# A change to a kernel

A Trainium2 kernel in raw Bass for eight cores. Each change is traced through the code before it is run; then its result is given, and at the end why.

## The inputs

From the reference program:

~~~python
D_MODEL = 1024
BATCH = 4
SEQ = 4096
DEPTH = 1
D_PLE = 256
D_MIX = 2 * D_MODEL
D_SSM = D_MIX // 2
D_CONF = D_MIX - D_SSM
SSM_HEAD_DIM = 64
SSM_HEADS = D_SSM // SSM_HEAD_DIM
SSM_GROUPS = 2
SSM_HPG = SSM_HEADS // SSM_GROUPS
SSM_STATE = 128
SSM_CONV_K = 4
CHUNK = 128
CONF_K = 31
LN_EPS = 1e-5
RMS_EPS = 1e-5
COLS = (D_SSM,
        D_SSM,
        SSM_GROUPS * SSM_STATE,
        SSM_GROUPS * SSM_STATE,
        SSM_HEADS,
        2 * D_CONF,
        D_CONF)
D_IN_PROJ = sum(COLS)
SPLITS = tuple(int(s) for s in np.cumsum(COLS)[:-1])
DEEPNORM_ALPHA = (2.0 * DEPTH) ** 0.25
DEEPNORM_BETA = (8.0 * DEPTH) ** -0.25
def setup_inputs(seed: int = 0) -> dict:
    key = jax.random.key(seed)
    ks = jax.random.split(key, 26)
    nrm = jax.random.normal
    f32 = jnp.float32
    x = nrm(ks[0], (BATCH, SEQ, D_MODEL), f32)
    p = nrm(ks[1], (DEPTH, BATCH, SEQ, D_PLE), f32)
    ln_emb_g = 1.0 + 0.02 * nrm(ks[2], (D_MODEL,), f32)
    ln_emb_b = 0.02 * nrm(ks[3], (D_MODEL,), f32)
    w_in = nrm(ks[4], (DEPTH, D_MODEL, D_IN_PROJ), f32) * D_MODEL ** -0.5
    d_xbc = D_SSM + 2 * SSM_GROUPS * SSM_STATE
    ssm_conv_w = nrm(ks[5], (DEPTH, SSM_CONV_K, d_xbc), f32) * SSM_CONV_K ** -0.5
    ssm_conv_b = 0.02 * nrm(ks[6], (DEPTH, d_xbc), f32)
    dt0 = jnp.exp(jax.random.uniform(ks[7], (DEPTH, SSM_HEADS), f32, np.log(1e-3), np.log(1e-1)))
    dt_bias = dt0 + jnp.log(-jnp.expm1(-dt0))
    a_log = jnp.log(jax.random.uniform(ks[8], (DEPTH, SSM_HEADS), f32, 1.0, 16.0))
    d_skip = 1.0 + 0.1 * nrm(ks[9], (DEPTH, SSM_HEADS), f32)
    ssm_norm_g = 1.0 + 0.02 * nrm(ks[10], (DEPTH, D_SSM), f32)
    b_glu = 0.02 * nrm(ks[11], (DEPTH, 2 * D_CONF), f32)
    conf_conv_w = nrm(ks[12], (DEPTH, CONF_K, D_CONF), f32) * CONF_K ** -0.5
    conf_conv_b = 0.02 * nrm(ks[13], (DEPTH, D_CONF), f32)
    conf_ln_g = 1.0 + 0.02 * nrm(ks[14], (DEPTH, D_CONF), f32)
    conf_ln_b = 0.02 * nrm(ks[15], (DEPTH, D_CONF), f32)
    w_out = nrm(ks[16], (DEPTH, D_MIX, D_MODEL), f32) * (DEEPNORM_BETA * (2.0 / (D_MIX + D_MODEL)) ** 0.5)
    b_out = 0.02 * nrm(ks[17], (DEPTH, D_MODEL), f32)
    ln1_g = 1.0 + 0.02 * nrm(ks[18], (DEPTH, D_MODEL), f32)
    ln1_b = 0.02 * nrm(ks[19], (DEPTH, D_MODEL), f32)
    w_ple_gate = nrm(ks[20], (DEPTH, D_MODEL, D_MODEL), f32) * D_MODEL ** -0.5
    w_ple_proj = nrm(ks[21], (DEPTH, D_PLE, D_MODEL), f32) * (DEEPNORM_BETA * (2.0 / (D_PLE + D_MODEL)) ** 0.5)
    ln2_g = 1.0 + 0.02 * nrm(ks[22], (DEPTH, D_MODEL), f32)
    ln2_b = 0.02 * nrm(ks[23], (DEPTH, D_MODEL), f32)
    return {"x": x, "p": p, "ln_emb_g": ln_emb_g, "ln_emb_b": ln_emb_b, "w_in": w_in,
            "ssm_conv_w": ssm_conv_w, "ssm_conv_b": ssm_conv_b, "dt_bias": dt_bias,
            "a_log": a_log, "d_skip": d_skip, "ssm_norm_g": ssm_norm_g, "b_glu": b_glu,
            "conf_conv_w": conf_conv_w, "conf_conv_b": conf_conv_b, "conf_ln_g": conf_ln_g,
            "conf_ln_b": conf_ln_b, "w_out": w_out, "b_out": b_out, "ln1_g": ln1_g,
            "ln1_b": ln1_b, "w_ple_gate": w_ple_gate, "w_ple_proj": w_ple_proj,
            "ln2_g": ln2_g, "ln2_b": ln2_b}
~~~

## The kernel

This version passes the check below. Parts that the changes do not touch are left out, as marked.

~~~python
import numpy as np
from contextlib import ExitStack
import concourse.bass as bass
import concourse.mybir as mybir
from concourse.bass_utils import run_bass_kernel_spmd
F32 = mybir.dt.float32
BF16 = mybir.dt.bfloat16
I32 = mybir.dt.int32
AF = mybir.ActivationFunctionType
ALU = mybir.AluOpType
D_MODEL = 1024
SEQ = 4096
# ... lines 13 to 33 left out
def seed_rsqrt(e, ve, y, n):
    return e.tensor_scalar(out=y[:, 0:n].bitcast(I32), in0=ve[:, 0:n].bitcast(I32), scalar1=-0.5, scalar2=MAGIC, op0=ALU.mult,
                           op1=ALU.add)
def newton(e, tk, ve, y, tb, n):
    for it in range(2):
# ... lines 39 to 42 left out
        tk.mark(e.tensor_scalar(out=tb[:, 0:n], in0=tb[:, 0:n], scalar1=-0.5, scalar2=1.5, op0=ALU.mult, op1=ALU.add))
# ... lines 44 to 49 left out
def newton_stt(e, tk, ve, y, tb, n):
    for it in range(2):
# ... lines 52 to 55 left out
        last = e.scalar_tensor_tensor(out=y[:, 0:n], in0=tb[:, 0:n], scalar=1.5, in1=y[:, 0:n], op0=ALU.add, op1=ALU.mult)
# ... lines 57 to 79 left out
def phase_ssd(nc, g):
# ... lines 81 to 112 left out
    S = sb(nc, st, "S", [128, 1024], F32)
# ... lines 114 to 135 left out
    def N(name):
        return newsem(nc, sems, "A_" + name)
    const_ld, xin_ld = N("const_ld"), [N(f"xin_ld{j}") for j in range(6)]
    wx_ld, wb_ld, wc_ld, wdt_ld, wz_ld = [N(f"wx_ld{j}") for j in range(4)], N("wb_ld"), N("wc_ld"), N("wdt_ld"), N("wz_ld")
    ident, konst, dg4, dDk, rk, abc_ok, dh_ok = N("ident"), N("konst"), N("dg4"), N("dDk"), N("rk"), N("abc_ok"), N("dh_ok")
    st_ok, rs_ok, xn_ok, lnT, hT_ok, hal_cp = N("st_ok"), N("rs_ok"), N("xn_ok"), N("lnT"), N("hT_ok"), N("hal_cp")
    pj, raw_ok, conv, xc_ok, zd, gz_ok = N("pj"), N("raw_ok"), N("conv"), N("xc_ok"), N("zd"), N("gz_ok")
    dtr, v_ok, e_ok, adt_ok, cum, exi_ok, ex_ok = N("dtr"), N("v_ok"), N("e_ok"), N("adt_ok"), N("cum"), N("exi_ok"), N("ex_ok")
    dec_ok, wpre_ok, chl, chl_ok = N("dec_ok"), N("wpre_ok"), N("chl"), N("chl_ok")
    t3_ok, t3_st, L_ld, R_ld = N("t3_ok"), N("t3_st"), N("L_ld"), [N("R_ld0"), N("R_ld1")]
    xT, bT, xdt_ok, xdd_ok, btm_ok, cbm_ok = N("xT"), N("bT"), N("xdt_ok"), N("xdd_ok"), N("btm_ok"), N("cbm_ok")
    seg, lq_ok, mt_ok, yoff, yo_ev, yd, yt_ok = N("seg"), N("lq_ok"), N("mt_ok"), N("yoff"), N("yo_ev"), N("yd"), N("yt_ok")
    snew, sdec, sadd, sbf_ok = N("snew"), N("sdec"), N("sadd"), N("sbf_ok")
    ytg, ss_ok, rms_ok, yn_ok, ynT, ys_ok, ys_st = N("ytg"), N("ss_ok"), N("rms_ok"), N("yn_ok"), N("ynT"), N("ys_ok"), [N("ys_st0"), N("ys_st1")]
    yn_last = N("yn_last")
    gb, ga, hb, sg_ok, s1_ok, u_ok, u_st = N("gb"), N("ga"), N("hb"), N("sg_ok"), N("s1_ok"), N("u_ok"), [N("u_st0"), N("u_st1")]
    sgh_ok, uh_ok, uh_st = N("sgh_ok"), N("uh_ok"), [N("uh_st0"), N("uh_st1")]
    tkd, tkp, tka = Tick(N("dve_chain")), Tick(N("pool_chain")), Tick(N("act_chain"))
# ... lines 154 to 246 left out
    def pool(e):
# ... lines 248 to 257 left out
        e.tensor_copy(out=g.identb[:, :], in_=g.identf[:, :]).then_inc(ident, 1)
# ... lines 259 to 312 left out
        e.tensor_scalar(out=NEGM[:, :, :], in0=U[:, :].unsqueeze(1).to_broadcast([128, 4, 128]), scalar1=30000.0, scalar2=-30000.0,
                        op0=ALU.mult, op1=ALU.add).then_inc(rk, 1)
# ... lines 315 to 330 left out
        for s in range(5, 9):
            if s == 5:
# ... lines 333 to 336 left out
                tkp.mark(e.tensor_tensor(out=d32, in0=g.identf[:, 0:32], in1=g.identf[:, 32:64], op=ALU.add))
                tkp.wait(e)
                tkp.mark(e.tensor_tensor(out=d32, in0=d32, in1=g.identf[:, 64:96], op=ALU.add))
                tkp.wait(e)
                tkp.mark(e.tensor_tensor(out=d32, in0=d32, in1=g.identf[:, 96:128], op=ALU.add))
# ... lines 342 to 346 left out
            for h in range(2):
# ... lines 348 to 385 left out
                tkp.mark(e.tensor_scalar(out=rve[:, :], in0=ss[pr % 2][:, :], scalar1=1.0 / 512.0, scalar2=RMS_EPS,
                                         op0=ALU.mult, op1=ALU.add))
# ... lines 388 to 403 left out
    def dve(e):
# ... lines 405 to 414 left out
        def hT_evac(r):
# ... lines 416 to 423 left out
            for k in range(8):
                ins = e.tensor_scalar(out=g.hT[:, q % 4, k, (r % 2) * 256:(r % 2) * 256 + 256].rearrange("p (a t) -> p a t", a=2),
                                      in0=src[:, :, k, :], scalar1=g.g0fm[:, k:k + 1], scalar2=g.b0fm[:, k:k + 1],
                                      op0=ALU.mult, op1=ALU.add)
            ins.then_inc(hT_ok, 1)
        def raw_ev(n):
# ... lines 430 to 438 left out
            elif m < 10 or q > 4:
# ... lines 440 to 449 left out
        def soft_a(src, n, c0):
            k = n // 16
            tkd.wait(e)
            tkd.mark(e.tensor_tensor(out=v3(v_[:, 0:n], k), in0=v3(src, k), in1=dtb[:, :].unsqueeze(1).to_broadcast([128, k, 16]),
                                     op=ALU.add))
# ... lines 455 to 458 left out
        def soft_b1(n):
# ... lines 460 to 467 left out
            tkd.mark(e.tensor_scalar(out=p_[:, 0:n], in0=w_[:, 0:n], scalar1=1.0 / 11.0, scalar2=1.0 / 9.0,
                                     op0=ALU.mult, op1=ALU.add))
# ... lines 470 to 478 left out
        def soft_b4(dst, n):
# ... lines 480 to 484 left out
            tkd.mark(e.scalar_tensor_tensor(out=dst[:, 0:n], in0=p_[:, 0:n], scalar=2.0, in1=v_[:, 0:n], op0=ALU.mult,
                                            op1=ALU.add))
# ... lines 487 to 516 left out
        def xdd_pre(c):
# ... lines 518 to 520 left out
            e.tensor_tensor(out=v3(xdd[c % 2][:, :]), in0=v3(g.psb(2)[:, :]), in1=bc(wpre[:, c * 16:(c + 1) * 16], 64),
                            op=ALU.mult).then_inc(xdd_ok, 1)
        def xdt_ev(c):
# ... lines 524 to 529 left out
            e.tensor_tensor(out=v3(xdt[c % 2][:, :]), in0=v3(g.psb(2)[:, :]),
                            in1=bc(dtq[q % 2][:, (c % 4) * 16:(c % 4) * 16 + 16], 64), op=ALU.mult).then_inc(xdt_ok, 1)
        def bcb_ev(c):
# ... lines 533 to 537 left out
            tkd.mark(e.tensor_copy(out=B_tm[c % 2][:, :], in_=g.psb(3)[:, 0:256]))
# ... lines 539 to 563 left out
        def yd_add(c):
            mi = c - 16
            for gg in range(2):
# ... lines 567 to 569 left out
                e.tensor_tensor(out=yt[c % 2][:, sl], in0=yt[c % 2][:, sl], in1=g.PS[6 + gg][:, :],
                                op=ALU.add).then_inc(yt_ok, 1)
        def s_add(c):
            mi = c - 16
            e.wait_ge(sdec, mi + 1)
            for gg in range(2):
                e.wait_ge(snew, 32 + 2 * mi + gg + 1)
                sl = slice(gg * 512, (gg + 1) * 512)
                e.tensor_tensor(out=S[:, sl], in0=S[:, sl], in1=g.PS[4 + gg][:, :], op=ALU.add).then_inc(sadd, 1)
        def glu(i):
# ... lines 580 to 589 left out
            e.scalar_tensor_tensor(out=u_fm[i % 2], in0=g.PS[1][:, :].rearrange("p (t f) -> p f t", f=4), scalar=g.bga[:, i:i + 1],
                                   in1=sgA.rearrange("p (t f) -> p f t", f=4), op0=ALU.add, op1=ALU.mult).then_inc(u_ok, 1)
        def halo_glu(i):
# ... lines 593 to 597 left out
            tkd.mark(e.scalar_tensor_tensor(out=sgh, in0=g.PS[3][:, 416:448], scalar=g.bga[:, i:i + 1], in1=sgh, op0=ALU.add,
# ... lines 599 to 615 left out
        for n in range(NB):
# ... lines 617 to 633 left out
            if n == 17:
# ... lines 635 to 637 left out
                for d in (1, 2, 4, 8):
                    tkd.wait(e)
                    ins = e.tensor_tensor(out=p_[:, 0:256 - 16 * d], in0=p_[:, 0:256 - 16 * d], in1=p_[:, 16 * d:256], op=ALU.add)
# ... lines 641 to 733 left out
        tkd.mark(e.tensor_scalar(out=rve[:, :], in0=ss[1][:, :], scalar1=1.0 / 512.0, scalar2=RMS_EPS, op0=ALU.mult, op1=ALU.add))
# ... lines 735 to 746 left out
    def act(e):
# ... lines 748 to 784 left out
        def btm(c):
# ... lines 786 to 788 left out
            e.activation(out=B_tm[c % 2][:, :], in_=g.psb(3)[:, 0:256], func=AF.Copy).then_inc(btm_ok, 1)
# ... lines 790 to 798 left out
        def sbf(mi):
# ... lines 800 to 802 left out
            e.activation(out=Sbf[:, :], in_=S[:, :], func=AF.Copy).then_inc(sbf_ok, 1)
# ... lines 804 to 814 left out
        def ys_ev(c):
# ... lines 816 to 819 left out
            e.activation(out=ysT[c % 2][:, :, :], in_=g.psb(2)[:, :].rearrange("p (a b) -> p a b", a=8),
                         func=AF.Copy).then_inc(ys_ok, 1)
# ... lines 822 to 929 left out
        for gg in range(2):
            ins = e.activation(out=yn[0][:, gg * 512:(gg + 1) * 512], in_=yt[0][:, gg * 512:(gg + 1) * 512], func=AF.Copy,
# ... lines 932 to 936 left out
    def pe(e):
        cnt = {"z": 0}
        def ln_T(r):
# ... lines 940 to 942 left out
            for a in range(2):
                for k in range(8):
                    ins = e.transpose(out=g.psb(4 + a)[:, k * 128:(k + 1) * 128], in_=xn[r % 2][:, a, k * 128:(k + 1) * 128],
                                      identity=g.identb[:, :])
# ... lines 947 to 999 left out
        def x_T(c):
            q, j = c // 4, c % 4
            for ct in range(8):
                ins = e.transpose(out=g.psb(2)[:, ct * 128:(ct + 1) * 128], in_=XC(q)[:, ct, j * 128:(j + 1) * 128],
                                  identity=g.identb[:, :])
            ins.then_inc(xT, 1)
        def b_T(c):
            q, j = c // 4, c % 4
            for b in range(2):
                ins = e.transpose(out=g.psb(3)[:, b * 128:(b + 1) * 128], in_=XC(q)[:, 8 + b, j * 128:(j + 1) * 128],
                                  identity=g.identb[:, :])
# ... lines 1011 to 1036 left out
        def segm(c, qq):
# ... lines 1038 to 1049 left out
            e.matmul(g.PS[4 + n % 2][:, :], lhsT=g.identb[:, :], rhs=NEGM[:, :, :].rearrange("p a b -> p (a b)"), start=True,
# ... lines 1051 to 1092 left out
        def yn_T(c):
# ... lines 1094 to 1101 left out
            for ct in range(8):
                ins = e.transpose(out=g.psb(2)[:, ct * 128:(ct + 1) * 128], in_=yn[c % 2][:, ct * 128:(ct + 1) * 128],
                                  identity=g.identb[:, :])
# ... lines 1105 to 1224 left out
                    if h == 0:
                        dt_raw(s)
                    else:
                        cums(s)
                segm(c1, 2)
                segm(c1, 3)
                if c0 >= 18:
                    yn_T(c0 - 1)
                if P:
                    convo(b)
                y_off(c0)
                if P:
                    z_unit(s, *zo[0])
                    convo(b + 1)
                y_diag(c0)
                if P:
                    z_unit(s, *zo[1])
                    convo(b + 2)
                if s == 8:
                    glu(3 * h + 1)
                if c0 < 31:
                    s_new(c0)
                if s == 8:
                    glu(3 * h + 2)
                if P:
                    proj(b + 3)
                    cnt["raw"] = b + 4
                    z_unit(s, *zo[2])
                    convo(b + 3)
                y_off(c1)
                if P:
                    proj(b + 4)
                    cnt["raw"] = b + 5
                y_diag(c1)
                if P:
                    convo(b + 4)
                    z_unit(s, *zo[3])
                if c1 < 31:
                    s_new(c1)
                if P:
                    proj(b + 5)
                    cnt["raw"] = b + 6
                    convo(b + 5)
        glu(6)
        glu(7)
        yn_T(30)
        yn_T(31)
    with nc.Block() as block:
        block.sync(sp)
        block.gpsimd(pool)
        block.vector(dve)
        block.scalar(act)
        block.tensor(pe)
    end_phase(nc, sems)
    st.close()
def phase_conf(nc, g):
    st = ExitStack()
    sems = []
    Wb, Wa = g.W1, g.W2
    Wcg = sb(nc, st, "Wcg", [128, 8, 1024], BF16)
    W31 = sb(nc, st, "W31", [128, 32, 8, 32, 4], BF16)
    W0 = sb(nc, st, "W0", [128, 32, 32, 2], BF16)
    ut = g.ut
    cvo = sb(nc, st, "cvo", [128, 4, 1024], F32)
    nn = [sb(nc, st, f"nn{j}", [128, 1024], F32) for j in range(2)]
    u_fm = [sb(nc, st, f"u_fm{j}", [128, 4, 128], BF16) for j in range(2)]
    sg = g.xq[:, :, :].rearrange("p a b -> p (a b)")[:, 4352:5376].bitcast(F32)
    gy = [sb(nc, st, f"gy{j}", [128, 1024], BF16) for j in range(2)]
    CB, CG, CL = (sb(nc, st, n, [128, 1024], F32) for n in ("CB", "CG", "CL"))
    bga, bgb = g.bga, g.bgb
    bst = [sb(nc, st, f"bstB{j}", [128, 2, 6], F32) for j in range(4)]
    mv = sb(nc, st, "mvB", [128, 4, 2], F32)
    ve, tb = sb(nc, st, "veB", [128, 4], F32), sb(nc, st, "tbB", [128, 4], F32)
    lr, ln = sb(nc, st, "lrB", [128, 4], F32), sb(nc, st, "lnB", [128, 4], F32)
    def N(name):
        return newsem(nc, sems, "B_" + name)
    cb_ld, bc_ld = N("cb_ld"), N("bc_ld")
    wg_ld = [N(f"wg_ld{j}") for j in range(2)]
    w31_d = N("w31_d")
    gb, ga, sg_ok, u_ok, u_st = N("gb"), N("ga"), N("sg_ok"), N("u_ok"), [N("u_st0"), N("u_st1")]
# ... lines 1305 to 1310 stand in the diff
    def sp(e):
        def store_u(qq, i):
            P = 8 * (qq - 1) + i
            e.wait_ge(u_ok, P + 1)
            e.dma_start(out=g.U_d[:, i * 128:(i + 1) * 128, 8 + 128 * qq:136 + 128 * qq].rearrange("f c t -> c f t"),
                        in_=u_fm[P % 2][:, :, :]).then_inc(u_st[P % 2], 16)
        def load_u(qq, h):
            for j in range(2):
                e.wait_ge(u_st[j], 16 * (4 * (qq - 1) + 2 * h + 2))
            e.wait_ge(cv, 8 * (qq - 1) + 4 * h + 4)
            for f in range(4):
                e.dma_start(out=ut[f * 32:(f + 1) * 32, 16 * h:16 * h + 16, :],
                            in_=g.U_d[f, h * 512:(h + 1) * 512, 128 * qq:128 * qq + 136].rearrange("(b c) t -> c b t", c=32)
                            ).then_inc(ut_ld[h], 16)
        e.dma_start(out=CB[:, :], in_=g.cbbc_d[:, :]).then_inc(cb_ld, 16)
        for q in range(3):
            for i in range(4):
                store_u(q + 1, i)
                if q == 0 and i == 0:
                    for t_, d_ in ((CG, g.cgbc_d), (CL, g.clbc_d)):
                        e.dma_start(out=t_[:, :], in_=d_[:, :]).then_inc(bc_ld, 16)
            load_u(q + 1, 0)
            for i in range(4, 8):
                store_u(q + 1, i)
            load_u(q + 1, 1)
    def w31_part(e, blk):
        e.tensor_tensor(out=W31[:, blk, :, :, :],
                        in0=g.taps[:, blk, 4:36].rearrange("p (j s) -> p j s", s=4).unsqueeze(2).to_broadcast([128, 8, 32, 4]),
                        in1=g.d32x[:, :, :].unsqueeze(1).to_broadcast([128, 8, 32, 4]), op=ALU.mult).then_inc(w31_d, 1)
    def pool(e):
        e.wait_ge(cv, 1)
        for j in range(2):
            e.dma_start(out=Wcg[:, :, j * 512:(j + 1) * 512],
                        in_=g.w_in[:, 4624 + j * 512:5136 + j * 512].rearrange("(k p) n -> p k n", p=128)).then_inc(wg_ld[j], 16)
        e.wait_ge(bc_ld, 32)
        def beta(n):
            x = nn[n % 2]
            e.wait_ge(ng_ok, n + 1)
            e.tensor_tensor(out=x[:, :], in0=x[:, :], in1=CL[:, :], op=ALU.add).then_inc(nb_ok, 1)
        for q in range(4):
            if q == 3:
                e.wait_ge(gb, 24)
                e.wait_ge(ga, 24)
# ... lines 1354 to 1367 stand in the diff
            e.wait_ge(sg_ok, P + 1)
            if P > 0:
                e.wait_ge(u_ok, P)
            tkd.mark(e.tensor_scalar_add(out=sg[:, :], in0=g.PS[2 * (P % 2)][:, :], scalar1=1.0))
            tkd.wait(e)
            e.wait_ge(ga, P + 1)
            if P >= 2:
                e.wait_ge(u_st[P % 2], 16 * (P // 2))
            e.scalar_tensor_tensor(out=u_fm[P % 2][:, :, :], in0=g.PS[2 * (P % 2) + 1][:, :].rearrange("p (t f) -> p f t", f=4),
                                   scalar=bga[:, i:i + 1], in1=sg[:, :].rearrange("p (t f) -> p f t", f=4), op0=ALU.add,
                                   op1=ALU.mult).then_inc(u_ok, 1)
        def conv_ev(q, gI):
            G = 8 * q + gI
            e.wait_ge(cv, G + 1)
            if q > 0 and gI == 0:
                e.wait_ge(nr_ok, 4 * q)
            e.tensor_tensor(out=cvo[:, :, gI * 128:(gI + 1) * 128].rearrange("p s (b c) -> p b s c", c=32),
                            in0=g.PS[4 + G % 2][:, :].rearrange("p (b c s) -> p b s c", b=4, s=4),
                            in1=CB[:, gI * 128:(gI + 1) * 128].rearrange("p (b c) -> p b c", c=32).unsqueeze(2).to_broadcast([128, 4, 4, 32]),
                            op=ALU.add).then_inc(cv_ok, 1)
        def half_stats(q, psi, c):
            e.wait_ge(cv_ok, 8 * q + 4 * c + 4)
            if q > 0:
                e.wait_ge(rs_ok, q)
            tkd.mark(e.bn_stats(out=bst[psi][:, c, :], in_=cvo[:, 3 - psi, c * 512:(c + 1) * 512]))
        def conv_stats(q, gI):
            conv_ev(q, gI)
            if gI >= 4:
                half_stats(q, gI - 4, 0)
        def stats(q):
            for psi in range(4):
                half_stats(q, psi, 1)
            tkd.wait(e)
            for psi in range(4):
                tkd.mark(e.bn_aggr(out=mv[:, psi, :], in_=bst[psi][:, :, :]))
            tkd.wait(e)
            if q > 0:
                e.wait_ge(nr_ok, 4 * q)
            tkd.mark(e.tensor_scalar_add(out=ve[:, :], in0=mv[:, :, 1], scalar1=LN_EPS))
            tkd.wait(e)
            tkd.mark(seed_rsqrt(e, ve, lr, 4))
            tkd.wait(e)
            tkd.mark(newton_stt(e, tkd, ve, lr, tb, 4))
            tkd.wait(e)
            e.scalar_tensor_tensor(out=ln[:, :], in0=mv[:, :, 0], scalar=-1.0, in1=lr[:, :], op0=ALU.mult,
                                   op1=ALU.mult).then_inc(rs_ok, 1)
# ... lines 1414 to 1419 stand in the diff
                        in1=g.d32x[:, :, 0:2].unsqueeze(1).to_broadcast([128, 32, 32, 2]), op=ALU.mult).then_inc(w31_d, 1)
        def part(gI):
            for blk in range(4 * gI, 4 * gI + 4):
                w31_part(e, blk)
        part(0)
        for i in range(4):
            glu(1, i)
            for gI in (2 * i, 2 * i + 1):
                if gI < 7:
                    part(gI + 1)
                if gI == 0:
                    e.wait_ge(cb_ld, 16)
                conv_stats(0, gI)
        for q in range(4):
            if q > 0:
                for i in range(4):
                    conv_stats(q, 2 * i)
                    if q < 3:
# ... lines 1438 to 1455 stand in the diff
            e.wait_ge(gb, P + 1)
            e.activation(out=g.PS[2 * (P % 2)][:, :], in_=g.PS[2 * (P % 2)][:, :], func=AF.Tanh, bias=bgb[:, i:i + 1],
                         scale=0.5).then_inc(sg_ok, 1)
# ... lines 1459 to 1465 stand in the diff
        def silu_g(n, h):
            e.wait_ge(gt, 2 * n + h + 1)
            if n >= 2 and h == 0:
# ... lines 1469 to 1475 stand in the diff
            e.wait_ge(yT, n + 1)
            e.activation(out=tokens(q, psi), in_=g.psb(7)[:, :].rearrange("p (a b) -> p a b", a=8), func=AF.Copy).then_inc(yc_ok, 1)
        for q in range(4):
            for i in range(4):
                if q < 3:
# ... lines 1481 to 1498 stand in the diff
            if first and P >= 2:
                e.wait_ge(u_ok, P - 1)
            for k in range(8):
                ins = e.matmul(g.PS[bank][:, :], lhsT=W[:, k, i * 128:(i + 1) * 128], rhs=g.hT[:, qq, k, :], start=(k == 0), stop=(k == 7))
            ins.then_inc(sem, 1)
        def glu_b(qq, i):
            half(qq, i, Wb, 2 * (i % 2), True, gb)
        def glu_a(qq, i):
            half(qq, i, Wa, 2 * (i % 2) + 1, False, ga)
        def conv(q, gI):
            G = 8 * q + gI
            if gI % 4 == 0:
                e.wait_ge(ut_ld[gI // 4], 64 * (q + 1))
            if G >= 2:
                e.wait_ge(cv_ok, G - 1)
            if q == 0:
                e.wait_ge(w31_d, 4 * gI + 5)
            for b in range(4):
                blk = 4 * gI + b
                o = b * 128
                for j in range(8, 0, -1):
                    e.matmul(g.PS[4 + G % 2][:, o:o + 128], lhsT=ut[:, blk, j:j + 128],
                             rhs=W31[:, blk, j - 1, :, :].rearrange("p a b -> p (a b)"), start=(j == 8), stop=False)
                ins = e.matmul(g.PS[4 + G % 2][:, o:o + 128].rearrange("p (c s) -> p c s", s=4)[:, :, 2:4], lhsT=ut[:, blk, 0:128],
                               rhs=W0[:, blk, :, :].rearrange("p a b -> p (a b)"), start=False, stop=True)
            ins.then_inc(cv, 1)
        def gate(n, h):
            q, psi = n // 4, n % 4
            if n == 0:
                e.wait_ge(wg_ld[h], 16)
            if 2 * n + h >= 1:
                e.wait_ge(g_ok, 2 * n + h)
            x = tokens(q, psi)
            for k in range(8):
# ... lines 1533 to 1539 stand in the diff
                ins = e.transpose(out=g.psb(7)[:, k * 128:(k + 1) * 128], in_=gy[n % 2][:, k * 128:(k + 1) * 128], identity=g.identb[:, :])
            ins.then_inc(yT, 1)
        for q in range(4):
            for i in range(4):
                if q > 0:
                    conv(q, 2 * i)
                if q < 3:
                    glu_b(q + 1, i)
                    glu_a(q + 1, i)
                if q == 0:
                    conv(q, 2 * i)
                if q > 0 and i == 0:
                    y_T(4 * q - 1)
                conv(q, 2 * i + 1)
            for i in range(4):
                n = 4 * q + i
                if q < 3:
                    glu_b(q + 1, 4 + i)
# ... lines 1558 to 1566 stand in the diff
        block.gpsimd(pool)
        block.vector(dve)
        block.scalar(act)
        block.tensor(pe)
    end_phase(nc, sems)
    st.close()
def phase_out(nc, g):
    NP = NCH // 2
    st = ExitStack()
    sems = []
    Wo = [W[:, :, :].rearrange("p a b -> p (a b)").rearrange("p (k n) -> p k n", k=16) for W in (g.W1, g.W2)]
    Wg = [sb(nc, st, f"Wg{j}", [128, 8, 512], BF16) for j in range(2)]
    Wp = sb(nc, st, "Wp", [128, 2, 1024], BF16)
    G0, G1, B1, G2, B2 = (sb(nc, st, n, [128, 1024], F32) for n in ("G0", "G1", "B1", "G2", "B2"))
    B0rows = sb(nc, st, "B0rows", [33, 1024], BF16)
    ngfm = sb(nc, st, "ngfm", [128, 8], F32)
    pT = sb(nc, st, "pT", [128, 2, NM], BF16)
    ys = [sb(nc, st, f"ys{j}", [128, 8, 256], BF16) for j in range(2)]
    xr = [sb(nc, st, f"xr{j}", [128, 1024], F32) for j in range(6)]
    h1 = [sb(nc, st, f"h1{j}", [128, 1024], F32) for j in range(6)]
    h1b = [sb(nc, st, f"h1b{j}", [128, 1024], BF16) for j in range(2)]
    h1T = [sb(nc, st, f"h1T{j}", [128, 8, 128], BF16) for j in range(2)]
    sg = [sb(nc, st, f"sgC{j}", [128, 512], F32) for j in range(2)]
    bst = [sb(nc, st, f"bstC{j}", [128, 2, 6], F32) for j in range(2)]
    def lnset(n):
        return {"mv": [sb(nc, st, f"{n}mv{j}", [128, 2, 2], F32) for j in range(2)],
                "tb": sb(nc, st, n + "tb", [128, 2], F32),
                "nm": sb(nc, st, n + "nm", [128, 2], F32),
                "r": [sb(nc, st, f"{n}r{j}", [128, 2], F32) for j in range(2)],
                "n": [sb(nc, st, f"{n}n{j}", [128, 2], F32) for j in range(2)]}
    l1, l2 = lnset("l1"), lnset("l2")
    f1, f2, hf = h1[0], h1[1], h1[2]
    def N(name):
        return newsem(nc, sems, "C_" + name)
    const_ld, row_ld, g0_ld, x_ld, ys_ld = N("const_ld"), N("row_ld"), N("g0_ld"), [N(f"x_ld{j}") for j in range(6)], [N("ys_ld0"), N("ys_ld1")]
    wo_ld, wg_ld, wp_ld, p_ld = g.wo_ld, [N(f"wg_ld{j}") for j in range(2)], N("wp_ld"), N("p_ld")
    kon_p, kon_d, wsc = N("kon_p"), N("kon_d"), N("wsc")
    t0_ok, g0_ok, op, r_ok = N("t0_ok"), N("g0_ok"), N("op"), N("r_ok")
    rs1, n1_ok, g1_ok, b1_ok, hb_ok, hT, h1_ok = N("rs1"), N("n1_ok"), N("g1_ok"), N("b1_ok"), N("hb_ok"), N("hT"), N("h1_ok")
    gt, pl, sg_ok, ra, rb = N("gt"), N("pl"), N("sg_ok"), N("ra"), N("rb")
    rs2, o_ok, og, ob, out_st = N("rs2"), N("o_ok"), N("og"), N("ob"), [N(f"out_st{j}") for j in range(6)]
    g1_d, b1_d, og_d, ob_d = N("g1_d"), N("b1_d"), N("og_d"), N("ob_d")
    tkd = Tick(N("dve_chain"))
    def sp(e):
        def load_x(m):
            if m >= 6:
                e.wait_ge(n1_ok, m - 5)
            e.dma_start(out=xr[m % 6][:, :], in_=g.xa[NM + m * 128:NM + (m + 1) * 128, :]).then_inc(x_ld[m % 6], 16)
        def load_ys(t):
            if t >= 2:
                e.wait_ge(op, 4 * (t - 1))
            e.dma_start(out=ys[t % 2][:, :, :], in_=g.YS_d[:, :, t * 256:(t + 1) * 256]).then_inc(ys_ld[t % 2], 16)
        def store(m):
            if m < NCH - 1:
                e.wait_ge(ob, m + 1)
            else:
                e.wait_ge(ob_d, 1)
            e.dma_start(out=g.out_d[m * 128:(m + 1) * 128, :], in_=h1[m % 6][:, :]).then_inc(out_st[m % 6], 16)
        for t_, d_ in ((f1[0:33, :], g.b0row_d), (f2[0:33, :], g.boutrow_d), (ngfm[:, :], g.ngfm_d)):
            e.dma_start(out=t_, in_=d_[:, :]).then_inc(row_ld, 16)
        load_ys(0)
        e.dma_start(out=G0[:, :], in_=g.g0bc_d[:, :]).then_inc(g0_ld, 16)
        for m in range(4):
            load_x(m)
        for t_, d_ in ((G1, g.g1bc_d), (B1, g.b1bc_d), (G2, g.g2bc_d), (B2, g.b2bc_d)):
            e.dma_start(out=t_[:, :], in_=d_[:, :]).then_inc(const_ld, 16)
        load_ys(1)
        for t in range(2, NP):
            load_x(2 * t)
            load_x(2 * t + 1)
            load_ys(t)
            if t >= 4:
                store(2 * t - 8)
                store(2 * t - 7)
        for m in range(2 * NP - 8, 2 * NP):
            store(m)
        for j in range(6):
            e.wait_ge(out_st[j], 16 * len(range(j, NCH, 6)))
    def pool(e):
        e.memset(g.ones33[:, :], 1.0).then_inc(kon_p, 1)
# ... lines 1647 to 1658 left out
        def scale_out(m):
# ... lines 1660 to 1663 left out
            e.tensor_tensor(out=o[:, :], in0=o[:, :], in1=B2[:, :], op=ALU.add).then_inc(ob, 1)
        def affine1(m):
# ... lines 1666 to 1669 left out
            e.tensor_tensor(out=x[:, :], in0=x[:, :], in1=B1[:, :], op=ALU.add).then_inc(b1_ok, 1)
# ... lines 1671 to 1685 left out
    def dve(e):
# ... lines 1687 to 1692 left out
        def chain(s, t, normed, done, bank):
# ... lines 1694 to 1702 left out
            for it in range(2):
# ... lines 1704 to 1710 left out
                tkd.mark(e.scalar_tensor_tensor(out=y if it == 0 else yp, in0=tb, scalar=1.5, in1=yp, op0=ALU.add, op1=ALU.mult))
# ... lines 1712 to 1714 left out
        def r_add(m, nb):
# ... lines 1716 to 1718 left out
            e.tensor_tensor(out=xr[m % 6][:, sl], in0=xr[m % 6][:, sl], in1=g.PS[(2 * m + nb) % 3][:, :], op=ALU.add).then_inc(r_ok, 1)
# ... lines 1720 to 1722 left out
        def hT_ev(m):
# ... lines 1724 to 1726 left out
            e.tensor_copy(out=h1T[m % 2][:, :, :], in_=g.psb(3)[:, :].rearrange("p (a b) -> p a b", a=8)).then_inc(h1_ok, 1)
# ... lines 1728 to 1731 left out
        def r2b(m):
            for nb in range(2):
# ... lines 1734 to 1737 left out
                e.scalar_tensor_tensor(out=h1[m % 6][:, sl], in0=h1[m % 6][:, sl], scalar=ALPHA, in1=g.PS[6 + nb][:, :], op0=ALU.mult,
                                       op1=ALU.add).then_inc(rb, 1)
            e.wait_ge(rb, 2 * m + 2)
            stats(h1[m % 6], l2, m)
        def affine(m, count, first, a, b, sem_a, sem_b):
# ... lines 1743 to 1746 left out
            e.tensor_tensor(out=x[:, :], in0=x[:, :], in1=b[:, :], op=ALU.add).then_inc(sem_b, 1)
        e.wait_ge(row_ld, 48)
        e.wait_ge(kon_p, 2)
        tkd.mark(e.scalar_tensor_tensor(out=f1[0:33, :], in0=f1[0:33, :], scalar=ALPHA, in1=f2[0:33, :], op0=ALU.mult, op1=ALU.add))
# ... lines 1751 to 1790 left out
    def act(e):
# ... lines 1792 to 1805 left out
        def hb(m):
            if m < NCH - 2:
                e.wait_ge(b1_ok, m + 1)
            elif m == NCH - 2:
# ... lines 1810 to 1814 left out
            e.activation(out=h1b[m % 2][:, :], in_=h1[m % 6][:, :], func=AF.Copy).then_inc(hb_ok, 1)
# ... lines 1816 to 1846 left out
    def pe(e):
# ... lines 1848 to 1868 left out
        def h_T(m):
# ... lines 1870 to 1874 left out
            for k in range(8):
                ins = e.transpose(out=g.psb(3)[:, k * 128:(k + 1) * 128], in_=h1b[m % 2][:, k * 128:(k + 1) * 128], identity=g.identb[:, :])
# ... lines 1877 to 1924 left out
def build():
# ... lines 1926 to 1951 left out
    with ExitStack() as st:
        g.st = st
        g.PSt = st.enter_context(nc.psum_tensor("bank", [128, 8, 512], F32))
        g.PS = [g.PSt[:, i, :] for i in range(8)]
        def psb(i):
            return g.PSt[:, i, :].bitcast(BF16)
        g.psb = psb
        R = "right"
        g.identf = sb(nc, st, "identf", [128, 128], F32, R)
        g.identb = sb(nc, st, "identb", [128, 128], BF16, R)
# ... lines 1962 to 2043 left out
    for core in range(8):
# ... lines 2045 to 2048 left out
    for core in range(8):
# ... lines 2050 to 2052 left out
~~~

## The check

Each version is built for the chip and then run in the instruction-level simulator with its race detector on. The run must end, and the outputs must be finite and agree with the reference within bounds. A version can fail by a data race, a semaphore race, a deadlock, NaN or inf, wrong values, a read of memory that it has not written, or a refusal by the build. The simulator fills memory that was never written with NaN and refuses most reads of bytes that still belong to an earlier tile. The race detector takes semaphore waits and drains, with what follows from them, as order. Queue order serves between TensorE's matmuls and transposes, except in the row-tile case below; on another engine it does not order a compute instruction's write after an earlier compute instruction's read, whatever the distance. It also counts as data races, when nothing orders them, two engines on one PSUM bank and 32-partition quadrant, reads included; two matmuls from different row tiles of one tiling mode into one bank and quadrant; and two Pool instructions in which different Q7 cores both read or both write the same 16 partitions, the cores being counted from each operand's start partition. A wait on an engine's compute instruction covers its earlier compute instructions. Most reads of SBUF or PSUM bytes last written under another tensor's name are refused, padding included.

## Change 1, to the kernel above

~~~diff
--- before.py
+++ after.py
@@ -1305,6 +1305,7 @@
     ut_ld, cv, cv_ok, rs_ok, nr_ok = g.ut_ld, N("cv"), N("cv_ok"), N("rs_ok"), N("nr_ok")
     ng_ok, nb_ok, ns_ok, y_ok, yT, yc_ok = N("ng_ok"), N("nb_ok"), N("ns_ok"), N("y_ok"), N("yT"), N("yc_ok")
     gt, g_ok = N("gt"), N("g_ok")
+    lb_ok, ly_ok = N("lb_ok"), N("ly_ok")
     tkd, tkp, tka = Tick(N("dve_chain")), Tick(N("pool_chain")), Tick(N("act_chain"))
     def tokens(q, psi):
         return g.hT[:, q, :, :].rearrange("p k (t f) -> p k f t", f=4)[:, :, psi, :]
@@ -1354,14 +1355,12 @@
                 for j, W in enumerate((g.W1, g.W2)):
                     e.dma_start(out=W[:, :, :].rearrange("p a b -> p (a b)").rearrange("p (k n) -> p k n", k=16),
                                 in_=g.w_out[:, j * 512:(j + 1) * 512].rearrange("(k p) n -> p k n", p=128)).then_inc(g.wo_ld[j], 16)
-            beta(4 * q)
-            for psi in range(4):
-                n = 4 * q + psi
-                e.wait_ge(ns_ok, n + 1)
-                e.wait_ge(g_ok, 2 * n + 2)
-                e.tensor_tensor(out=gy[n % 2][:, :], in0=gy[n % 2][:, :], in1=nn[n % 2][:, :], op=ALU.mult).then_inc(y_ok, 1)
-                if psi < 3:
-                    beta(n + 1)
+            else:
+                for n in range(4 * q, 4 * q + 4):
+                    beta(n)
+                    e.wait_ge(ns_ok, n + 1)
+                    e.wait_ge(g_ok, 2 * n + 2)
+                    e.tensor_tensor(out=gy[n % 2][:, :], in0=gy[n % 2][:, :], in1=nn[n % 2][:, :], op=ALU.mult).then_inc(y_ok, 1)
     def dve(e):
         def glu(qq, i):
             P = 8 * (qq - 1) + i
@@ -1414,6 +1413,18 @@
         def gam(n):
             e.wait_ge(nr_ok, n + 1)
             e.tensor_tensor(out=nn[n % 2][:, :], in0=nn[n % 2][:, :], in1=CG[:, :], op=ALU.mult).then_inc(ng_ok, 1)
+        def last_beta(n):
+            x = nn[n % 2]
+            e.wait_ge(ng_ok, n + 1)
+            e.tensor_tensor(out=x[:, :], in0=x[:, :], in1=CL[:, :], op=ALU.add).then_inc(lb_ok, 1)
+        def last_mult(n):
+            e.wait_ge(ns_ok, n + 1)
+            e.wait_ge(g_ok, 2 * n + 2)
+            e.tensor_tensor(out=gy[n % 2][:, :], in0=gy[n % 2][:, :], in1=nn[n % 2][:, :], op=ALU.mult).then_inc(ly_ok, 1)
+        def yc_ev(n, k0, k1):
+            e.wait_ge(yT, n + 1)
+            e.tensor_copy(out=tokens(3, n % 4)[:, k0:k1, :], in_=g.psb(7)[:, k0 * 128:k1 * 128].rearrange("p (a b) -> p a b", a=k1 - k0)
+                          ).then_inc(yc_ok, 1)
         e.wait_ge(g.d32_ok, 1)
         e.wait_ge(g.tap_ld, 48)
         e.tensor_tensor(out=W0[:, :, :, :], in0=g.taps[:, :, 2:4].unsqueeze(2).to_broadcast([128, 32, 32, 2]),
@@ -1438,18 +1449,26 @@
                         glu(q + 1, i)
                     conv_stats(q, 2 * i + 1)
             stats(q)
-            for i in range(4):
-                n = 4 * q + i
-                if q < 3:
+            if q < 3:
+                for i in range(4):
+                    n = 4 * q + i
+                    if n == 0:
+                        e.wait_ge(bc_ld, 32)
+                    gam(n)
                     glu(q + 1, 4 + i)
-                if n == 0:
-                    e.wait_ge(bc_ld, 32)
-                gam(n)
-                if q == 3 and i > 0:
-                    e.wait_ge(yT, n)
-                    e.tensor_copy(out=tokens(q, i - 1), in_=g.psb(7)[:, :].rearrange("p (a b) -> p a b", a=8)).then_inc(yc_ok, 1)
-        e.wait_ge(yT, 16)
-        e.tensor_copy(out=tokens(3, 3), in_=g.psb(7)[:, :].rearrange("p (a b) -> p a b", a=8)).then_inc(yc_ok, 1)
+        for n in (12, 13):
+            gam(n)
+            last_beta(n)
+        last_mult(12)
+        gam(14)
+        last_beta(14)
+        last_mult(13)
+        gam(15)
+        last_beta(15)
+        last_mult(14)
+        last_mult(15)
+        yc_ev(14, 0, 8)
+        yc_ev(15, 0, 4)
     def act(e):
         def sig_b(qq, i):
             P = 8 * (qq - 1) + i
@@ -1459,7 +1478,9 @@
         def norm(n):
             q, psi = n // 4, n % 4
             e.wait_ge(rs_ok, q + 1)
-            if n >= 2:
+            if n >= 14:
+                e.wait_ge(ly_ok, n - 13)
+            elif n >= 2:
                 e.wait_ge(y_ok, n - 1)
             e.activation(out=nn[n % 2][:, :], in_=cvo[:, 3 - psi, :], func=AF.Identity, bias=ln[:, psi:psi + 1],
                          scale=lr[:, psi:psi + 1]).then_inc(nr_ok, 1)
@@ -1469,7 +1490,10 @@
                 e.wait_ge(yT, n - 1)
             e.activation(out=gy[n % 2][:, h * 512:(h + 1) * 512], in_=g.PS[6][:, :], func=AF.Silu).then_inc(g_ok, 1)
         def silu_n(n):
-            e.wait_ge(nb_ok, n + 1)
+            if n < 12:
+                e.wait_ge(nb_ok, n + 1)
+            else:
+                e.wait_ge(lb_ok, n - 11)
             e.activation(out=nn[n % 2][:, :], in_=nn[n % 2][:, :], func=AF.Silu).then_inc(ns_ok, 1)
         def yc_ev(n):
             q, psi = n // 4, n % 4
@@ -1481,18 +1505,36 @@
                     sig_b(q + 1, i)
                 if q > 0 and i == 0:
                     yc_ev(4 * q - 1)
-            for i in range(4):
-                n = 4 * q + i
-                if q < 3:
+            if q < 3:
+                for i in range(4):
+                    n = 4 * q + i
                     sig_b(q + 1, 4 + i)
-                silu_g(n, 0)
-                if i > 0:
-                    silu_n(n - 1)
-                silu_g(n, 1)
-                norm(n)
-                if i > 0 and q < 3:
-                    yc_ev(n - 1)
-            silu_n(4 * q + 3)
+                    if i > 0:
+                        silu_n(n - 1)
+                    silu_g(n, 0)
+                    norm(n)
+                    silu_g(n, 1)
+                    if i > 0:
+                        yc_ev(n - 1)
+                silu_n(4 * q + 3)
+        for n in (12, 13):
+            silu_g(n, 0)
+            silu_g(n, 1)
+            norm(n)
+        silu_n(12)
+        norm(14)
+        silu_n(13)
+        silu_g(14, 0)
+        silu_g(14, 1)
+        norm(15)
+        silu_n(14)
+        yc_ev(12)
+        silu_g(15, 0)
+        silu_g(15, 1)
+        silu_n(15)
+        yc_ev(13)
+        e.wait_ge(yT, 16)
+        e.activation(out=tokens(3, 3)[:, 4:8, :], in_=g.psb(7)[:, 512:1024].rearrange("p (a b) -> p a b", a=4), func=AF.Copy)
     def pe(e):
         def half(qq, i, W, bank, first, sem):
             P = 8 * (qq - 1) + i
@@ -1533,7 +1575,10 @@
                 ins = e.matmul(g.PS[6][:, :], lhsT=x[:, k, :], rhs=Wcg[:, k, h * 512:(h + 1) * 512], start=(k == 0), stop=(k == 7))
             ins.then_inc(gt, 1)
         def y_T(n):
-            e.wait_ge(y_ok, n + 1)
+            if n < 12:
+                e.wait_ge(y_ok, n + 1)
+            else:
+                e.wait_ge(ly_ok, n - 11)
             if n > 0:
                 e.wait_ge(yc_ok, n)
             for k in range(8):
@@ -1558,9 +1603,12 @@
                 gate(n, 0)
                 if q < 3:
                     glu_a(q + 1, 4 + i)
+                elif i > 1:
+                    y_T(n - 2)
                 gate(n, 1)
-                if i > 0:
+                if q < 3 and i > 0:
                     y_T(n - 1)
+        y_T(14)
         y_T(15)
     with nc.Block() as block:
         block.sync(sp)
~~~

### Trace

1. The diff, hunk by hunk.
 - New semaphores `lb_ok`, `ly_ok`.
 - Pool: betas and multiplies now run only for n = 0..11. For q = 3 only the two `w_out` DMAs remain. Touches `nn`, `gy`, `nb_ok`, `y_ok`.
 - DVE helpers: `last_beta` (`nn`, `CL`, `lb_ok`), `last_mult` (`gy`, `nn`, `ly_ok`), `yc_ev(n, k0, k1)` (bank 7 to `tokens(3, ·)`, `yc_ok`).
 - DVE loop: `gam(n)` now precedes `glu(q + 1, 4 + i)`; an explicit tail handles n = 12..15.
 - ACT `norm`: n = 14, 15 wait on `ly_ok` instead of `y_ok`.
 - ACT `silu_n`: n >= 12 waits on `lb_ok`.
 - ACT loop: `silu_n(n - 1)` moves before `silu_g(n, 0)`, and `norm(n)` before `silu_g(n, 1)`. A tail follows for n = 12..15, with a half evacuation of bank 7 at its end.
 - PE `y_T`: n >= 12 waits on `ly_ok`.
 - PE loop at q = 3: `y_T(n - 2)` sits between the gates for i = 2, 3; then come `y_T(14)` and `y_T(15)`.

2. Pool and semaphore totals. `y_ok` and `nb_ok` now end at 12. Their largest remaining waits are `norm(13)`, which waits `y_ok >= 12`, `y_T(11)`, which waits 12, and `silu_n(11)`, which waits `nb_ok >= 12`. All are reachable. `lb_ok` ends at 4 and its largest wait is 15 - 11 = 4. `ly_ok` ends at 4 and its largest wait is also 4.

3. Does the ACT reordering for q < 3 lock up? At n = 0 there is no `silu_n`; `silu_g(0,0)` needs `gt` 1, then `norm(0)` raises `nr_ok` to 1 and frees `gam(0)`. At n = 5, `silu_n(4)` needs `nb_ok >= 5`, from `beta(4)`, from `ng_ok` 5, from `gam(4)`, from `norm(4)`, which ACT issued earlier. `norm(5)` needs `y_ok >= 4`, the multiply of n = 3, whose `silu_n(3)` is also earlier. DVE now sits at `gam(5)` before the `glu` for i = 1; PE's `glu_b` of that i waits only for `u_ok` P - 1, which the preceding group has supplied. At n = 11 the same chain holds, and `silu_n(11)` follows the loop. No cycle.

4. Pool's `beta(n)` now comes after the multiply of n - 1, not before. That multiply needs `ns_ok` n and `g_ok` 2n. `silu_n(n - 1)` and `silu_g(n - 1, 1)` are both ahead of anything on ACT that needs `beta(n)`. Closed.

5. Tail, first part. ACT issues `silu_g(12, ·)`, `norm(12)`, `silu_g(13, ·)`, `norm(13)`. The gates need `g_ok` 24 to 27, and `gy` reuse needs `yT` 11 and 12, which `y_T(10)` and `y_T(11)` give. DVE runs `gam(12)`, `last_beta(12)`, `gam(13)`, `last_beta(13)`, so `lb_ok` is 2. `silu_n(12)` gives `ns_ok` 13 and `last_mult(12)` raises `ly_ok` to 1. `norm(14)` overwrites `nn[0]` only after `ly_ok >= 1`, so the multiply's read is done.

6. Tail, middle. Could `silu_g(14, 0)` wait for a transpose stuck behind a gate? It needs `gt` 29 and `yT >= 13`. PE issues `gate(14, 0)`, which needs `g_ok` 28, then `y_T(12)`, which needs `ly_ok` 1 and `yc_ok` 12 (ACT's evacuations 0..11). Both come. `gate(14, 1)` needs `g_ok` 29, from `silu_g(14, 0)`. `norm(15)` needs `ly_ok` 2, from `last_mult(13)`, after `gam(14)` and `silu_n(13)`. `silu_g(15, 0)` needs `yT` 14; `y_T(13)` needs `yc_ok` 13, from ACT's `yc_ev(12)` just before. It proceeds.

7. Tail, end. `silu_n(15)` needs `lb_ok` 4, given after `norm(15)`. `last_mult(14)` and `last_mult(15)` follow. ACT's `yc_ev(13)` makes `yc_ok` 14, `y_T(14)` makes `yT` 15, DVE's `yc_ev(14, 0, 8)` makes `yc_ok` 15, and `y_T(15)` makes `yT` 16. DVE cannot raise `yc_ok` ahead of ACT, because its wait `yT >= 15` implies `yc_ok >= 14`. The two incrementing engines are ordered, and no deadlock appears.

8. Token writes. Do evacuations overwrite tokens a gate still needs? `tokens(3, 0)` is written after `yT` 13, and its gates precede `y_T(12)` in PE order; matmuls complete in program order. Other psi values select other interleaved columns. Closed.

9. The shared last evacuation. DVE runs `yc_ev(15, 0, 4)`: `e.wait_ge(yT, n + 1)`, thus `yT >= 16`, then a copy from `g.psb(7)[:, 0:512]`. ACT runs `e.wait_ge(yT, 16)`, then an activation from `g.psb(7)[:, 512:1024]`. Are these separate banks? `psb(i)` is `g.PSt[:, i, :].bitcast(BF16)`: 512 fp32 become 1024 bf16, 2048 bytes, one bank. So both halves are bank 7, bytes 0..1023 and 1024..2047, on all 128 partitions and so all four quadrants.

10. Does anything order those two reads? ACT's preceding instruction is `yc_ev(13)`; the last read waits on nothing DVE raises after its copy, since `yT` 16 comes from PE. DVE waits on nothing that ACT raises after its half; ACT's half has no increment at all. Both are released by the same event. The Trainium skill's PSUM page says two engines on the same bank and quadrant collide, reads against reads and disjoint columns included. The destinations `tokens(3, 3)[:, 0:4]` and `[:, 4:8]` are disjoint in SBUF, but that leaves the PSUM side open. The check counts this conflict as a data race.

11. Weighing. All counts reach their targets, operands are legal (VectorE and ScalarE reading PSUM, writing bf16 to SBUF), and slot reuse is guarded. The unordered pair on bank 7 after `yT` 16 exists on every schedule. The forecast is a data race, a PSUM bank conflict between VectorE and ScalarE at the last evacuation.

Verdict before the run: it fails with a data race (chance of passing: 4 in 100).

### Result

The version failed with a data race.

~~~text
PsumBankConflict: PSUM bank conflict (core 0): DVE READ(bank) and the earlier Activation READ(bank) both use PSUM bank 7, partitions 0-31, and nothing orders them: the earlier instruction is Activation instruction #500 and engine DVE is only synchronized with Activation instructions through #499.
Prior Instruction I-9140 : ACT Activation out=[dt.bfloat16@hT_s_set+14339:[[16384, 128], [4, 512]]] in=[dt.bfloat16@bank_set+7680:[[8192, 128], [1, 512]], 0, 1, 0] func=ActivationFunctionType.Copy 
Current Instruction I-8904 : DVE TensorCopy out=[dt.bfloat16@hT_s_set+12291:[[16384, 128], [4, 512]]] in=[dt.bfloat16@bank_set+7168:[[8192, 128], [1, 512]]]  update:S[B_yc_ok]++1
~~~

## Trying a fix

Steps 9 and 10 found this. The message's Activation #500 reads from bank offset 7680 and the DVE copy from 7168, the two halves of bank 7; DVE is synchronized with Activation only through #499. A repair needs one wait between these two reads.

~~~diff
--- before.py
+++ after.py
@@ -1535,4 +1535,5 @@
         yc_ev(13)
         e.wait_ge(yT, 16)
+        e.wait_ge(yc_ok, 16)
         e.activation(out=tokens(3, 3)[:, 4:8, :], in_=g.psb(7)[:, 512:1024].rearrange("p (a b) -> p a b", a=4), func=AF.Copy)
     def pe(e):
~~~

`yc_ok` gets 14 counts from ACT and two from DVE, so 16 arrives only when DVE's last copy has completed, and ACT's half then reads bank 7 alone. DVE's copy needs only `yT` 16, so no cycle forms, and nothing else raises `yc_ok`. ACT's half still has no increment and relies on the end of the phase, whose code is left out; that and a fault hidden behind the first are the remaining risks, both small. Chance of passing: 92 in 100.

The patched version passed the check.

The pass confirms that ordering the two reads of bank 7 ends the conflict in the simulator, and that nothing behind it fails; the patched version was not run on a chip. It cures the fault, since ACT's half now starts after DVE's copy has completed. It gives up the overlap of the two halves; the split itself and the rest of the tail stay.

## Why change 1 failed

The rule is the check's, and the Trainium skill's PSUM page states it for the chip: VectorE and ScalarE on one bank and quadrant collide, two reads included. Before the change DVE alone evacuated `tokens(3, 3)`, in one `tensor_copy` of the whole bank, so no second reader needed an order. On a chip the failing version risks error 1004 and wrong values whenever the reads overlap (not run).

The trace in hindsight. Steps 9 and 10 decided it and hold: both halves were placed in bank 7, and the absence of an order between the two reads was shown from the waits.

One step is false, though the forecast does not rest on it. Step 4 says Pool's `beta(n)` "now comes after the multiply of n - 1, not before". The removed loop already called `beta(n + 1)` after the multiply of n, so Pool's order for n = 0..11 did not change.

The pass of the patched version settles for the simulator that the reordered tail ends without deadlock, as steps 5 to 7 argued.

To carry over. When one PSUM evacuation is split between VectorE and ScalarE, check that the halves lie in different banks or quadrants, or that a semaphore orders the two reads; disjoint columns of one bank are not enough. The same holds for any two accesses by different engines to one bank and quadrant.
